# A change to a kernel

A Trainium2 kernel in Tile. Each change is traced through the code before it is run; then its result is given, and at the end why.

## The inputs

From the reference program:

~~~python
D_MODEL = 1024
BATCH = 1
SEQ = 512
DEPTH = 1
MIX_W = D_MODEL
RET_HEADS = 4
RET_V_W = MIX_W // 2
RET_VAL_DIM = RET_V_W // RET_HEADS
RET_KEY_DIM = RET_VAL_DIM // 2
RET_QK_W = RET_HEADS * RET_KEY_DIM
RET_CHUNK = 128
DIFF_HEADS = 4
DIFF_V_W = MIX_W - RET_V_W
DIFF_HEAD_DIM = DIFF_V_W // (2 * DIFF_HEADS)
DIFF_QK_W = DIFF_HEADS * 2 * DIFF_HEAD_DIM
Q_BLOCK = 128
IN_SIZES = (RET_QK_W, RET_QK_W, RET_V_W, RET_V_W, DIFF_QK_W, DIFF_QK_W, DIFF_V_W)
IN_W = sum(IN_SIZES)
REL_BUCKETS = 32
REL_MAX_DIST = 128
N_EXPERTS = 32
TOP_K = 4
D_FF = D_MODEL
SWIGLU_ALPHA = 1.702
SWIGLU_LIMIT = 7.0
MOE_BLOCK = 128
NORM_EPS = 1e-6
kernel_name = "hymba_style_retention_diffattn_moe_adaln"
_drawn_inputs = setup_inputs
def setup_inputs(seed: int = 0) -> dict:
    key = jax.random.key(seed)
    ks = jax.random.split(key, 22)
    D, E, F = D_MODEL, N_EXPERTS, D_FF
    nrm = lambda k, shape, s: jax.random.normal(k, shape, jnp.float32) * s
    return {
        "x": nrm(ks[0], (BATCH, SEQ, D), 1.0),
        "c": nrm(ks[1], (BATCH, D), 1.0),
        "w_ada": nrm(ks[2], (DEPTH, D, 6 * D), 0.5 * D ** -0.5),
        "b_ada": nrm(ks[3], (DEPTH, 6 * D), 0.01),
        "norm1_w": 1.0 + nrm(ks[4], (DEPTH, D), 0.02),
        "w_in": nrm(ks[5], (DEPTH, D, IN_W), D ** -0.5),
        "lam_q1": nrm(ks[6], (DEPTH, DIFF_HEAD_DIM), 0.1),
        "lam_k1": nrm(ks[7], (DEPTH, DIFF_HEAD_DIM), 0.1),
        "lam_q2": nrm(ks[8], (DEPTH, DIFF_HEAD_DIM), 0.1),
        "lam_k2": nrm(ks[9], (DEPTH, DIFF_HEAD_DIM), 0.1),
        "subln_w": 1.0 + nrm(ks[10], (DEPTH, 2 * DIFF_HEAD_DIM), 0.02),
        "rel_bias": nrm(ks[11], (REL_BUCKETS, DIFF_HEADS), 0.5),
        "w_out": nrm(ks[12], (DEPTH, MIX_W, D), MIX_W ** -0.5),
        "norm2_w": 1.0 + nrm(ks[13], (DEPTH, D), 0.02),
        "w_router": nrm(ks[14], (DEPTH, D, E), D ** -0.5),
        "b_router": nrm(ks[15], (DEPTH, E), 0.01),
        "w1": nrm(ks[16], (DEPTH, E, D, 2 * F), D ** -0.5),
        "b1": nrm(ks[17], (DEPTH, E, 2 * F), 0.01),
        "w2": nrm(ks[18], (DEPTH, E, F, D), F ** -0.5),
        "b2": nrm(ks[19], (DEPTH, E, D), 0.01),
        "normf_w": 1.0 + nrm(ks[20], (D,), 0.02),
    }
def setup_inputs(seed=0):
    import zlib
    import numpy as np
    out = dict(_drawn_inputs(seed))
    spreads = {}
    factors = {'b_ada': 3.231,
     'norm1_w': 6.033,
     'lam_q1': 200.0,
     'lam_k1': 4.813,
     'lam_q2': 3.669,
     'lam_k2': 8.0,
     'subln_w': 7.594,
     'norm2_w': 3.618,
     'b_router': 6.99,
     'b1': 8.0,
     'b2': 64.0,
     'normf_w': 24.526}
    for name, (base, spread) in spreads.items():
        noise = np.random.default_rng([zlib.crc32(name.encode()), seed]).standard_normal(out[name].shape)
        drawn = base * np.exp(spread * noise) if base else spread * noise
        out[name] = jnp.asarray(drawn.astype(out[name].dtype))
    for name, factor in factors.items():
        out[name] = (out[name] * factor).astype(out[name].dtype)
    return out
~~~

## The kernel

This version passes the check below. Parts that the changes do not touch are left out, as marked.

~~~python
import math
from contextlib import ExitStack
from itertools import chain
import numpy as np
import concourse.bass as bass
import concourse.tile as tile
from concourse import mybir
from concourse._compat import with_exitstack
F32 = mybir.dt.float32
F32R = mybir.dt.float32r
BF16 = mybir.dt.bfloat16
I32 = mybir.dt.int32
U32 = mybir.dt.uint32
AF = mybir.ActivationFunctionType
ALU = mybir.AluOpType
AX = mybir.AxisListType
P = 128
D = 1024
S = 512
NT = S // P
KT = D // P
E = 32
TOPK = 4
H = 4
EPS = 1e-6
LAM0 = 0.2
PAGE = 1024
NPAGES = 48
OFF = 4096.0
# ... lines 30 to 35 stand in the diff
        self.nc = nc
        self.at = (nc.sbuf_usable_end - NPAGES * PAGE * 4) // 32 * 32
        nc.sbuf_top = self.at
        self.tensors = {}
        self.freed = dict.fromkeys(range(NPAGES), 0)
        self.clock = 0
# ... lines 42 to 45 left out
    def n_pairs(self):
        return sum(q in self.freed and q + 1 in self.freed for q in range(0, NPAGES, 2))
    def find(self, n):
        step = min(n, 2)
        runs = [s for s in range(0, NPAGES - n + 1, step) if all(q in self.freed for q in range(s, s + n))]
# ... lines 51 to 59 left out
    def free(self, s, n):
        self.clock += 1
        for q in range(s, s + n):
            assert q not in self.freed
            self.freed[q] = self.clock
# ... lines 65 to 69 left out
class Buf:
    def __init__(self, mem, n):
        self.mem, self.n = mem, n
        self.s = mem.alloc(n)
    @property
    def ap(self):
        return self.mem.view(self.s, self.n, F32)
    @property
    def r(self):
        return self.mem.view(self.s, self.n, F32R)
    def free(self):
        self.mem.free(self.s, self.n)
class Stream:
    def __init__(self, nc, mem):
        self.nc, self.mem = nc, mem
        self.items = []
        self.bufs = {}
        self.next = 0
        self.keep = 0
        self.conv = None
    def add(self, src, pages, shape):
        self.items.append((src, pages, shape))
        return len(self.items) - 1
# ... lines 93 to 107 left out
    def pump(self):
        while self.next < len(self.items):
            n = self.items[self.next][1]
            if n == 0:
                self.issue()
                continue
            kept = self.keep
            if self.conv is not None:
                kept += 2 * (self.conv.ahead - len(self.conv.made))
            if self.mem.n_free - n < kept or self.mem.find(n) is None:
                return
            if self.conv is not None and self.conv.pairs and 2 * (self.mem.n_pairs - n // 2) < kept:
                return
            self.issue()
# ... lines 122 to 125 left out
    def done(self, i):
        self.bufs.pop(i).free()
        self.pump()
    def take(self, i):
        self.get(i)
        return self.bufs.pop(i)
def weave(main, side, n_main, n_side):
    done = 0
# ... lines 134 to 138 left out
    for _ in main:
        pass
    for _ in side:
        pass
def both(a, b, n):
    for i, _ in enumerate(a):
# ... lines 145 to 148 left out
class Engine:
    def __init__(self, tc, engine):
        self.tc, self.engine, self.pin = tc, engine, False
    def __getattr__(self, name):
        f = getattr(self.engine, name)
        def issue(*args, **kw):
            ins = f(*args, **kw)
            return self.tc.keep_in_program_order(ins) if self.pin else ins
        return issue
@with_exitstack
def decoder_layer(ctx, tc, t, out):
    nc = tc.nc
    pe, dve, act, pool = Engine(tc, nc.tensor), Engine(tc, nc.vector), Engine(tc, nc.scalar), nc.gpsimd
    cp = ctx.enter_context(tc.tile_pool(name="cp", bufs=1))
    pp = ctx.enter_context(tc.tile_pool(name="pp", bufs=1, space=bass.MemoryType.PSUM))
    dp = ctx.enter_context(tc.tile_pool(name="dp", bufs=1, space=bass.MemoryType.DRAM))
    mem = Pages(nc)
    ps = pp.tile([P, 8 * 512], F32, name="ps")
    def bank(b, n=1):
        return ps[:, b * 512:(b + n) * 512]
# ... lines 169 to 174 stand in the diff
    def ada_chunk(j, kp):
        src = w_ada[kp * 256:(kp + 1) * 256, j * D:(j + 1) * D].rearrange("(k p) n -> p k n", p=P)
        return st.add(src, 2, (2, D))
    def col_chunk(c0):
        return st.add(w_in[:, c0:c0 + 256].rearrange("(k p) n -> p k n", p=P), 2, (8, 256))
# ... lines 180 to 182 left out
    xs = [st.add(x[i * P:(i + 1) * P, :], 1, (D,)) for i in range(NT)]
    ada = {}
    win = {}
    for j in (1, 0):
        ada[j] = [(ada_chunk(j, i), (2 * i, 2 * i + 1)) for i in range(3)]
        ada[j] += [(st.add(w_ada[k * P:(k + 1) * P, j * D:(j + 1) * D], 1, (1, D)), (k,)) for k in (6, 7)]
    later = [(j, i) for j in (2, 3, 4, 5) for i in range(4)]
    def some_ada(n):
        for _ in range(n):
# ... lines 192 to 210 left out
    xs2 = [st.add(x[i * 256:(i + 1) * 256, :].rearrange("(k p) n -> p k n", p=P), 2, (2, D)) for i in range(2)]
    w1c, w2c = {}, {}
    for e in range(E + 1):
        if e < E:
            w1c[e] = [st.add(w1[e, k * P:(k + 1) * P, :], 2, (2 * D,)) for k in range(KT)]
        if e > 0:
            w2c[e - 1] = [
# ... lines 218 to 223 stand in the diff
    act.dma_start(vrow, t["p_vrow"])
    ident = cp.tile([P, P], F32, name="ident")
    act.dma_start(ident, t["c_ident"])
    lq = cp.tile([2, 2, 64], F32, name="lq")
    cst = cp.tile([P, 472], F32, name="cst")
    rb = cp.tile([E + 1, H], F32, name="rb")
    br = cp.tile([1, E], F32, name="br")
    wr = cp.tile([P, KT, E], F32, name="wr")
    ohb = Buf(mem, 2)
    oh = ohb.ap[0:E + 1, 0:640]
    def later_dma(dst, src):
        tc.keep_in_program_order(act.dma_start(dst, src))
# ... lines 236 to 244 left out
    iota1, tri, iota32, sel64 = cst[:, 0:128], cst[:, 128:256], cst[:, 256:288], cst[:, 288:352]
    ids = cst[:, 352:360]
    k4 = cst[:, 360:364]
    spare = cst[:, 366:368]
# ... lines 249 to 260 left out
        return bass.AP(tensor=src.tensor, offset=src.offset + r * D, ap=[[0, P], [1, D]])
    small = {}
    def sm(name, shape, dt=F32):
        if name not in small:
            small[name] = cp.tile(shape, dt, name=name)
        return small[name]
# ... lines 267 to 294 left out
    def ada_first(j, i):
# ... lines 296 to 298 left out
        for k, kk in enumerate(ks):
            for c in range(2 if kk == KT - 1 else 1):
                cs = slice(c * 512, (c + 1) * 512) if kk == KT - 1 else slice(0, D)
# ... lines 302 to 324 left out
        act.activation(xv, xv, AF.Copy, scale=xrs[:, i:i + 1])
# ... lines 326 to 353 left out
    class Conv:
# ... lines 355 to 357 left out
        def add(self, chunk, pick, shape, last):
            self.units.append((chunk, pick, shape, last))
            return len(self.units) - 1
        def make(self):
            chunk, pick, shape, last = self.units[self.next]
            raw = pick(st.get(chunk))
            b = Buf(mem, 2)
            hl = b.r.rearrange("p (h n) -> p h n", h=2)
            def v(i):
                return hl[:, i, :] if len(shape) == 1 else hl[:, i, :].rearrange("p (a b) -> p a b", a=shape[0])
            act.activation(v(0), raw, AF.Copy)
            ins = dve.tensor_tensor(v(1), raw, v(0).bitcast(F32), op=ALU.subtract)
            if last:
                st.done(chunk)
            self.made[self.next] = (b, v(0), v(1))
            self.next += 1
            return ins
        def get(self, u):
            while self.next <= u:
                self.make()
            return self.made[u][1:]
        def done(self, u):
            self.made.pop(u)[0].free()
        def run(self):
            while self.next < len(self.units) and len(self.made) < self.ahead:
                self.make()
    class Whole(Conv):
        pairs = True
        def run(self):
# ... lines 387 to 393 stand in the diff
            self.made[self.next] = ((h, b), h.r, b.r)
            self.next += 1
            return ins
        def done(self, u):
            for b in self.made.pop(u)[0]:
                b.free()
            st.pump()
    cv = Conv(3)
    st.conv = cv
# ... lines 403 to 423 left out
    def three(o, aH, aL, bH, bL, first, last):
        pe.matmul(o, aH, bH, start=first, stop=False)
        pe.matmul(o, aH, bL, start=False, stop=False)
        pe.matmul(o, aL, bH, start=False, stop=last)
    def proj_cols(name, i, b, evac):
        u = cu[name, i]
        wH, wL = cv.get(u)
# ... lines 431 to 440 left out
    def proj_rows(name, evac):
        for u4 in range(4):
            u = cu[name, u4]
            wH, wL = cv.get(u)
            for kk in range(2):
                k = 2 * u4 + kk
                for i in range(NT):
                    tt = slice(i * P, (i + 1) * P)
# ... lines 449 to 458 left out
    g1_row, sh2_row, a2_row, g2_row = (b.ap for b in rows)
    sh2T = sm("sh2T", [P, KT])
    lgc = sm("lgc", [P, E])
    def ada_row(j):
        a = acc_buf[j % 2].ap
        hb = Buf(mem, 1)
        aH, aL = hb.r, acc_buf[j % 2].r
        act.activation(aH, a, AF.Copy)
        dve.tensor_tensor(aL, a, aH.bitcast(F32), op=ALU.subtract)
        yield
        for n in range(2):
            cs = slice(n * 512, (n + 1) * 512)
# ... lines 471 to 503 left out
    st.keep = 2
# ... lines 505 to 528 left out
        dve.tensor_reduce(lsum, lprod, axis=AX.X, op=ALU.add)
# ... lines 530 to 541 left out
        later_dma(bands, bass.AP(tensor=band_dram.tensor, offset=band_dram.offset, ap=[[0, P], [1, H * 640]]))
        yield
        later_dma(biasv, bass.AP(tensor=bands.tensor, offset=bands.offset + 127,
                                     ap=[[H * 640 - 1, P], [640, H], [1, 512]]))
# ... lines 546 to 558 left out
        st.keep = 12
# ... lines 560 to 562 left out
    yy = [Buf(mem, 2) for _ in range(2)]
# ... lines 564 to 607 left out
    def diff_values(u):
# ... lines 609 to 613 left out
        if h == H - 1:
            act.activation(ydv[qt], bank(7), AF.Copy)
            rs = norm_heads(ydv[qt], qt % 2)
            for hh in range(H):
                cs = slice(hh * P, (hh + 1) * P)
# ... lines 619 to 630 left out
    def rope_evac(dst, o):
# ... lines 632 to 635 left out
        dve.tensor_tensor(dst, m1, m2, op=ALU.add)
# ... lines 637 to 639 left out
    def second_proj():
        for name, dst in (("qr", qrv), ("kr", krv)):
            for s in range(2):
                yield from proj_cols(name, s, s, lambda o, d=dst[:, s, :]: rope_evac(d, o))
        yield from proj_rows("vr", lambda i, o: act.activation(vrv[:, i, :], o, AF.Copy))
    st.keep = 0
# ... lines 646 to 651 stand in the diff
    decv = decay.ap.rearrange("p (h n) -> p h n", h=H)
    scb = [Buf(mem, 1), Buf(mem, 1)]
    def ret_scores(u):
        qt, h = divmod(u, H)
        b, r = bank(4 + u % 2), slice(64 * (h % 2), 64 * (h % 2) + 64)
# ... lines 657 to 662 left out
    def ret_values(u):
        qt, h = divmod(u, H)
        yb = bank(6 + qt % 2)
        for d in range(qt + 1):
            pe.matmul(yb[:, h * P:(h + 1) * P], scb[u % 2].ap[:, d * P:(d + 1) * P],
                      vrv[:, qt - d, h * P:(h + 1) * P], start=(d == 0), stop=(d == qt))
        if h == H - 1:
            rs = norm_heads(yb, qt % 2)
            for hh in range(H):
                cs = slice(hh * P, (hh + 1) * P)
# ... lines 673 to 682 left out
    cvo = Conv(3)
    for u in range(8):
        cvo.add(wo[u // 2], lambda r, s=u % 2: r.rearrange("p (k n) -> p k n", k=4)[:, 2 * s:2 * s + 2, :], (2, 512), u % 2 == 1)
    def last_proj():
        for i, _ in enumerate(proj_rows("gr", gate_evac)):
            if i > 5:
                cvo.make()
            yield
    st.keep = 6
    weave(last_proj(), both(ret_side(), ada_side((5,)), 3), 8, 25)
    acc_buf[1].free()
    for i in range(NT):
        dve.tensor_tensor(yrv[i], yrv[i], grv[:, i, :], op=ALU.mult)
    for b in [qr, kr, vr, gr, decay] + scb:
# ... lines 697 to 730 stand in the diff
        mH, mL = mHL[i].r[:, 0:D], mHL[i].r[:, D:2 * D]
        act.activation(mH[:, 0:512], bank(b), AF.Copy)
        act.activation(mH[:, 512:1024], bank(b + 1), AF.Copy, scale=subl)
        dve.tensor_tensor(mL[:, 0:512], bank(b), mH[:, 0:512].bitcast(F32), op=ALU.subtract)
        dve.scalar_tensor_tensor(mL[:, 512:1024], bank(b + 1), subl, mH[:, 512:1024].bitcast(F32),
                                 op0=ALU.mult, op1=ALU.subtract)
    n2rs = [sm(f"n2r{i}", [P, 1]) for i in range(NT)]
    n2s = sm("n2s", [P, NT, 2])
    def mix_bank(i, n):
        return bank(4 + i % 2 if n else i)
    def mix_unit(i, n, u):
        mH, mL = (mHL[i].r[:, h * D:(h + 1) * D].rearrange("p (k t) -> p k t", k=KT) for h in range(2))
        wH, wL = cvo.get(4 * n + u)
        for k in range(2 * u, 2 * u + 2):
            three(mix_bank(i, n), mH[:, k, :], mL[:, k, :], wH[:, k % 2, :], wL[:, k % 2, :], k == 0, k == KT - 1)
    def mix_sum(i, n):
        ss = n2s[:, i, :]
        b = mix_bank(i, n)
        cs = slice(n * 512, (n + 1) * 512)
        xv, tv = xt[i][:, cs], h2b[i].ap[:, cs]
        dve.tensor_tensor(tv, b, g1_row[:, cs], op=ALU.mult)
        dve.tensor_tensor(xv, xv, tv, op=ALU.add)
        act.activation(b, xv, AF.Square, accum_out=ss[:, n:n + 1])
        dve.tensor_tensor(tv, xv, a2_row[:, cs], op=ALU.mult)
        if n == 1:
            act.dma_start(x1_dram[i * P:(i + 1) * P, :], xt[i])
    def rsqrt_rows(i):
        ss = n2s[:, i, :]
        dve.tensor_tensor(ss[:, 0:1], ss[:, 0:1], ss[:, 1:2], op=ALU.add)
# ... lines 760 to 768 stand in the diff
            c0 = n * 512 + k * P
            pe.transpose(b[:, k * P:(k + 1) * P], h2b[i].ap[:, c0:c0 + P], ident)
        act.activation(h2T.ap[:, n * 512:(n + 1) * 512], b, AF.Copy)
    def logits(i, n):
        for k in range(4 * n, 4 * n + 4):
# ... lines 774 to 780 stand in the diff
        dve.tensor_copy(f4, i8[:, 0:TOPK])
        dve.tensor_tensor(o4s[:, i], iota32.unsqueeze(1).to_broadcast([P, TOPK, E]),
                          f4.unsqueeze(2).to_broadcast([P, TOPK, E]), op=ALU.is_equal)
        with nc.allow_low_precision("zeros and ones"):
            dve.tensor_reduce(Mb[:, i, :], o4s[:, i].rearrange("p k e -> p e k"), axis=AX.X, op=ALU.add)
    def places(i):
        pos = bank(1)[:, i * E:(i + 1) * E]
        for j in range(i):
            pe.matmul(pos, onesb, Mb[:, j, :], start=(j == 0), stop=False)
        pe.matmul(pos, trib, Mb[:, i, :], start=(i == 0), stop=True)
    def one_hot(i):
        pos = bank(1)[:, i * E:(i + 1) * E]
        dve.scalar_tensor_tensor(posm[:, i, :], pos, 1.0, Mb[:, i, :], op0=ALU.add, op1=ALU.mult)
        dve.tensor_scalar(OH[:, i, :], iota1, posm[:, i, 0:1], None, op0=ALU.is_equal)
    def norm_rows(i, n):
        cs = slice(n * 512, (n + 1) * 512)
        hv = h2b[i].ap
        dve.scalar_tensor_tensor(hv[:, cs], hv[:, cs], n2rs[i], sh2_row[:, cs], op0=ALU.mult, op1=ALU.add)
# ... lines 799 to 885 stand in the diff
    first_rows(last, range(KT))
# ... lines 887 to 918 stand in the diff
            cs = slice(n * 512, (n + 1) * 512)
            act.activation(hb.r[:, cs], bank(b + n), AF.Copy)
            dve.tensor_tensor(lb.r[:, cs], bank(b + n), hb.r[:, cs].bitcast(F32), op=ALU.subtract)
    def turn(src, hb, lb):
        for k in range(KT):
            pe.transpose(bank(4 + k // 4)[:, (k % 4) * P:(k % 4 + 1) * P], src[:, k * P:(k + 1) * P], ident)
        turned(4, hb, lb)
    def turn_hidden(hb, lb):
        src = sg.ap.rearrange("q (i p k) -> q i k p", i=4, k=2)
        for k in range(KT):
            pe.transpose(bank(4 + k // 4)[:, (k % 4) * P:(k % 4 + 1) * P], src[:, k // 2, k % 2, :], ident)
        turned(4, hb, lb)
    def parts(hb, lb, k):
        cs = slice(k * P, (k + 1) * P)
        return hb.r[:, cs], lb.r[:, cs]
    def w1_start(e):
        for n in range(4):
            h = n // 2
            pe.matmul(bank(n), selr[:, h * E + e:h * E + e + 1].to_broadcast([P, P]),
                      b12.r[:, n % 2 * 512:(n % 2 + 1) * 512], start=True, stop=False)
    def w1_unit(e, u):
        k = u // 2
        wH, wL = cm.get(u1[e][k])
# ... lines 942 to 951 stand in the diff
        swiglu_out(n, sg, ub)
    def swiglu_in(n, sg, ub):
        hid = bank(2 * n, 2).rearrange("p (f two) -> p f two", two=2)
        cs = slice(n * 512, (n + 1) * 512)
        act.activation(sg.ap[:, cs], hid[:, :, 0], AF.Silu, scale=ALPHA)
        dve.tensor_scalar(ub.ap[:, cs], hid[:, :, 1], -LIMIT + 1.0, LIMIT + 1.0, op0=ALU.max, op1=ALU.min)
    def swiglu_out(n, sg, ub):
        cs = slice(n * 512, (n + 1) * 512)
        dve.scalar_tensor_tensor(sg.ap[:, cs], sg.ap[:, cs], SILU_MAX, ub.ap[:, cs], op0=ALU.min, op1=ALU.mult)
    def w2_bank(e):
        return 6 if e < E - 1 else 0
    def w2_unit(e, u):
        wH, wL = cm.get(u2[e][u // 2])
        ah, al = parts(*((aH, aL) if e < E - 1 else (XH, XL)), u)
        for n in range(2):
            cs = slice(u % 2 * D + n * 512, u % 2 * D + (n + 1) * 512)
            three(bank(w2_bank(e) + n), ah, al, wH[:, cs], wL[:, cs], u == 0, u == KT - 1)
        if u % 2:
            cm.done(u2[e][u // 2])
            cm.run()
    def result_last(e):
        yt, yh, yl = Buf(mem, 1), Buf(mem, 1), Buf(mem, 1)
# ... lines 974 to 980 stand in the diff
    def combine(e, i):
        w = oht[e][:, i * P:(i + 1) * P]
        for n in range(2):
            for part in yhl[e]:
                pe.matmul(bank(2 * i + n), w, part.r[:, n * 512:(n + 1) * 512],
                          start=(e == E - LAST and part is yhl[e][0]), stop=(e == E - 1 and part is yhl[e][1]))
    sums = []
    def gather_sums():
        xt.append(Buf(mem, 1).ap)
        nc.sync.dma_start(xt[NT], spread(t["p_brow"], 5))
        for i in range(NT):
            xt[i] = Buf(mem, 1).ap
            nc.sync.dma_start(xt[i], x1_dram[i * P:(i + 1) * P, :])
            sums.append(Buf(mem, 1))
            pool.dma_start(sums[i].ap, y_dram[i * P:(i + 1) * P, :])
    def add_sums(i):
        dve.tensor_tensor(sums[i].ap, sums[i].ap, g2_row, op=ALU.mult)
# ... lines 998 to 1011 stand in the diff
        for n in range(2):
            pe.matmul(bank(o + n), gT[:, i * P:(i + 1) * P], b12.r[0:3 * E, D + n * 512:D + (n + 1) * 512],
                      start=True, stop=True)
        act.activation(b.ap, bank(o, 2), AF.Copy)
        act.dma_start(y_dram[i * P:(i + 1) * P, :], b.ap)
        b.free()
# ... lines 1018 to 1025 stand in the diff
    left = cp.tile([P, 3, E], F32, name="left")
    c3 = cp.tile([P, 3, E], F32, name="c3")
    def count_extra():
        cnt = bank(5)[:, 0:E]
        for i in range(NT):
            pe.matmul(cnt, onesb, Mb[:, i, :], start=(i == 0), stop=(i == NT - 1))
        for m in range(3):
            dve.tensor_scalar(left[:, m, :], cnt, float(P * (m + 1)), None, op0=ALU.is_gt)
        nx = sm("nx", [P, 1])
        dve.tensor_reduce(nx, left.rearrange("p m e -> p (m e)"), axis=AX.X, op=ALU.add)
        dve.tensor_copy(nextra, nx)
    def extra(h2e, XT, wk, se, ue, aT, ye, OHe, EX):
        OHt = OHe.ap[:, 0:512].rearrange("p (i s) -> p i s", i=NT)
        OGt = OHe.ap[:, 512:1024].rearrange("p (i s) -> p i s", i=NT)
        mx, ev, oe = sm("ex_mx", [P, 1]), sm("ex_ev", [P, 1]), EX.ap[:, 0:256].rearrange("p (n g e) -> p n g e", n=2, g=4)
        mm, mb = sm("ex_mm", [P, 3]), sm("ex_mb", [P, 1])
        tt, pv, gv = sm("t4", [P, TOPK, E]), sm("ex_p", [P, NT]), sm("ex_g", [P, NT])
# ... lines 1043 to 1047 left out
        dve.tensor_tensor(left, left, c3, op=ALU.subtract)
        pool.memset(oe, 0.0)
        for n in range(2):
            for g in range(2):
                dve.tensor_reduce(oe[:, n, 2 * g + n, :], c3.rearrange("p m e -> p e m"), axis=AX.X, op=ALU.add)
        dve.tensor_reduce(mm, c3, axis=AX.X, op=ALU.add)
        dve.tensor_tensor(mm, mm, k4[:, 1:4], op=ALU.mult)
        dve.tensor_reduce(mb, mm, axis=AX.X, op=ALU.add)
        dve.tensor_tensor(tt[:, 0, :], oe[:, 0, 0, :], iota32, op=ALU.mult)
        dve.tensor_reduce(ev, tt[:, 0, :], axis=AX.X, op=ALU.add)
        dve.tensor_scalar(ev, ev, float(D), None, op0=ALU.mult)
        dve.tensor_scalar(off, rows8, ev, None, op0=ALU.add)
        dve.tensor_copy(offi, off)
        oeb = oe[:, 0, 0, :].unsqueeze(1).to_broadcast([P, NT, E])
        dve.tensor_tensor(tt, posm, oeb, op=ALU.mult)
# ... lines 1063 to 1070 stand in the diff
            dve.tensor_scalar(OGt[:, i, :], OHt[:, i, :], gv[:, i:i + 1], None, op0=ALU.mult)
        for n in range(2):
            pe.transpose(bank(6 + n)[:, 0:P], oe[:, n].rearrange("p g e -> p (g e)"), ident)
            act.activation(oeT[:, n, :], bank(6 + n)[:, 0:P], AF.Copy)
        for k in range(KT):
# ... lines 1076 to 1078 left out
        act.activation(XT.ap, bank(4, 2), AF.Copy)
        for k in range(KT):
            w = wk[k % 2]
            pool.indirect_dma_start(out=w.ap, out_offset=None, in_=t["w1"].rearrange("l e d f -> (l e d) f"),
                                    in_offset=bass.IndirectOffsetOnAxis(ap=offi[:, k:k + 1], axis=0),
                                    bounds_check=E * D - 1, oob_is_err=False)
            for n in range(4):
                cs = slice(n * 512, (n + 1) * 512)
# ... lines 1087 to 1095 left out
        for k in range(KT):
            w = wk[k % 2].ap[:, 0:D]
            pool.indirect_dma_start(out=w, out_offset=None, in_=t["w2"].rearrange("l e f d -> (l e f) d"),
                                    in_offset=bass.IndirectOffsetOnAxis(ap=offi[:, k:k + 1], axis=0),
                                    bounds_check=E * D - 1, oob_is_err=False)
            for n in range(2):
                cs = slice(n * 512, (n + 1) * 512)
                pe.matmul(bank(6 + n), aT.ap[:, k * P:(k + 1) * P], w[:, cs], start=(k == 0), stop=(k == KT - 1))
        act.activation(ye.ap, bank(6, 2), AF.Copy, scale=1.0 / ALPHA)
        for i in range(NT):
            pe.transpose(bank(4)[:, i * P:(i + 1) * P], OGt[:, i, :], ident)
        act.activation(OHe.ap[:, 0:512], bank(4), AF.Copy)
        for i in range(NT):
            b = 2 * (i % 2)
            for n in range(2):
                pe.matmul(bank(b + n), OHt[:, i, :], ye.ap[:, n * 512:(n + 1) * 512], start=True, stop=True)
# ... lines 1112 to 1117 stand in the diff
    for e in range(E + 1):
        if e < E:
# ... lines 1120 to 1147 stand in the diff
            for u in range(8):
# ... lines 1149 to 1154 stand in the diff
                    turn_hidden(XH, XL)
                if e == E - LAST + 1 and u >= 4:
                    add_sums(u - 4)
            if e - 1 >= E - LAST:
                result_last(e - 1)
            else:
                result(e - 1)
            if e == E - LAST:
                gather_sums()
        else:
            for n in range(2):
                swiglu_in(n, sg, ub)
            for i in range(2, NT):
# ... lines 1168 to 1179 stand in the diff
    n3s, n3r = ([sm(f"n3{c}{h}", [P, 2]) for h in range(2)] for c in "sr")
    def finish(add):
        for i in range(NT):
            if add:
                dve.tensor_tensor(xt[i], xt[i], bank(2 * i, 2), op=ALU.add)
# ... lines 1185 to 1187 left out
        for h in range(2):
            rsqrt(n3r[h], n3s[h], 2 + h, 1.0 / D)
        for i in range(NT):
# ... lines 1191 to 1193 left out
            elif i == 1:
                act.activation(ob[i].ap, xn[i].ap, AF.Copy, scale=rs)
# ... lines 1196 to 1279 left out
~~~

## The check

Each version is built for the chip and then run in the instruction-level simulator with its race detector on. The run must end, and the outputs must be finite and agree with the reference within bounds. A version can fail by a data race, a semaphore race, a deadlock, NaN or inf, wrong values, a read of memory that it has not written, or a refusal by the build. The simulator fills memory that was never written with NaN and refuses most reads of bytes that still belong to an earlier tile. Tile gives a tile its slot at its first write; tiles of one tag take their slots in the order in which the code first writes them, while other ready work may be reordered; a deadlock over slots is found when the kernel is built. The race detector takes semaphore waits and drains, with what follows from them, as order. Queue order serves between TensorE's matmuls and transposes, except in the row-tile case below; on another engine it does not order a compute instruction's write after an earlier compute instruction's read, whatever the distance. It also counts as data races, when nothing orders them, two engines on one PSUM bank and 32-partition quadrant, reads included; two matmuls from different row tiles of one tiling mode into one bank and quadrant; and two Pool instructions in which different Q7 cores both read or both write the same 16 partitions, the cores being counted from each operand's start partition. A wait on an engine's compute instruction covers its earlier compute instructions. Most reads of SBUF or PSUM bytes last written under another tensor's name are refused, padding included.

## Change 1, to the kernel above

~~~diff
--- before.py
+++ after.py
@@ -30,6 +30,7 @@
 LIMIT = 7.0
 ALPHA = 1.702
 LAST = 2
+PLAIN = (5, 7)
 SILU_MAX = ALPHA * LIMIT / (1.0 + math.exp(-ALPHA * LIMIT))
 class Pages:
     def __init__(self, nc):
@@ -169,6 +170,7 @@
     h2_dram = dp.tile([S, D], F32, name="h2_dram")
     x1_dram = dp.tile([S, D], F32, name="x1_dram")
     y_dram = dp.tile([S, D], F32, name="y_dram")
+    tab = [dp.tile([P * E, 2], F32, name=f"tab{i}") for i in range(NT)]
     w_ada, w_in, w_out, w1, w2 = t["w_ada"][0], t["w_in"][0], t["w_out"][0], t["w1"][0], t["w2"][0]
     x = t["x"][0]
     st = Stream(nc, mem)
@@ -218,6 +220,11 @@
                 st.add(w2[e - 1, i * 256:(i + 1) * 256, :].rearrange("(p k) n -> p (k n)", k=2), 2, (2 * D,))
                 for i in range(4)
             ]
+    zero = Buf(mem, 1)
+    pool.memset(zero.ap[:, 0:2 * E], 0.0)
+    for i in range(NT):
+        pool.dma_start(tab[i].rearrange("(s e) t -> s (e t)", e=E), zero.ap[:, 0:2 * E])
+    zero.free()
     st.keep = 16
     st.pump()
     vrow = cp.tile([33, P], F32, name="vrow")
@@ -387,7 +394,12 @@
             while self.next < len(self.units) and len(self.made) < self.ahead and mem.find(2) is not None:
                 self.make()
         def make(self):
-            b = st.take(self.units[self.next][0])
+            chunk, _, _, split = self.units[self.next]
+            b = st.take(chunk)
+            if not split:
+                self.made[self.next] = ((b,), None, None)
+                self.next += 1
+                return
             h = Buf(mem, 2)
             act.activation(h.r, b.ap, AF.Copy)
             ins = dve.tensor_tensor(b.r, b.ap, h.r.bitcast(F32), op=ALU.subtract)
@@ -646,6 +658,13 @@
     weave(second_proj(), diff_side(), 16, 43)
     for b in [qd, kd, vd, bias, rope, rtmp] + spb + aab:
         b.free()
+    b12, braw = Buf(mem, 2), Buf(mem, 2)
+    act.dma_start(braw.ap, t["p_b12"])
+    odd = braw.ap[:, 0:D].rearrange("p (n two) -> p n two", two=2)[:, :, 1]
+    dve.tensor_scalar(odd, odd, 1.0, None, op0=ALU.add)
+    act.activation(b12.r, braw.ap, AF.Copy)
+    dve.tensor_tensor(b12.r[64:128, :], braw.ap[64:128, :], b12.r[64:128, :].bitcast(F32), op=ALU.subtract)
+    braw.free()
     gr, decay = Buf(mem, 2), Buf(mem, 2)
     grv = gr.ap.rearrange("p (i n) -> p i n", i=NT)
     act.dma_start(decay.ap, t["c_decay"])
@@ -697,34 +716,23 @@
         b.free()
     hH.free()
     hL.free()
-    b12, braw = Buf(mem, 2), Buf(mem, 2)
-    act.dma_start(braw.ap, t["p_b12"])
-    def biases():
-        raw, part = braw.ap, b12.r
-        odd = raw[:, 0:D].rearrange("p (n two) -> p n two", two=2)[:, :, 1]
-        dve.tensor_scalar(odd, odd, 1.0, None, op0=ALU.add)
-        act.activation(part, raw, AF.Copy)
-        dve.tensor_tensor(part[64:128, :], raw[64:128, :], part[64:128, :].bitcast(F32), op=ALU.subtract)
-        braw.free()
     xp = [st.take(i) for i in xs2]
     xt = [xp[i // 2].ap[:, i % 2 * D:(i % 2 + 1) * D] for i in range(NT)]
-    mHL = [Buf(mem, 2) for _ in range(NT)]
-    h2T = Buf(mem, 1)
-    h2b = [Buf(mem, 1) for _ in range(NT)]
-    Xg = [Buf(mem, 1) for _ in range(2)]
-    for b in Xg:
-        pool.memset(b.ap, 0.0)
-    st.conv = cvo
-    st.keep = 6
-    cvo.ahead = 4
-    cvo.run()
-    VAL = cp.tile([P, NT, E, 4], F32R, name="VAL")
+    mHL = {}
+    st.conv = None
+    st.keep = NPAGES
+    cvo.ahead = 8
+    gg = cp.tile([P, NT, E], F32, name="gg")
+    pay = cp.tile([P, NT, TOPK, 2], F32, name="pay")
+    idr = cp.tile([P, NT, 4], F32R, name="idr")
     posm = cp.tile([P, NT, E], F32, name="posm")
     Mb = cp.tile([P, NT, E], BF16, name="Mb")
     for i in range(NT):
-        dve.tensor_copy(VAL[:, i, :, 0], ids[:, i:i + 1].to_broadcast([P, E]))
+        dve.tensor_copy(idr[:, i, :], ids[:, i:i + 1].to_broadcast([P, 4]))
+        dve.tensor_copy(pay[:, i, :, 0], ids[:, i:i + 1].to_broadcast([P, TOPK]))
     def mix_turn(i):
-        b = 4 + 2 * (i % 2)
+        b = (4, 6, 6, 2)[i]
+        mHL[i] = Buf(mem, 2)
         for n, y in enumerate((yrv, ydv)):
             for h in range(H):
                 pe.transpose(bank(b + n)[:, h * P:(h + 1) * P], y[i][:, h * P:(h + 1) * P], ident)
@@ -760,9 +768,13 @@
         rsqrt(n2rs[i], ss[:, 0:1], i % 2, 1.0 / D)
     OH = cp.tile([P, NT, P], F32R, name="OH")
     m8s = cp.tile([P, NT, 8], F32, name="m8s")
-    chosen = Buf(mem, 1)
-    o4s = chosen.ap[:, 0:512].rearrange("p (i k e) -> p i k e", i=NT, k=TOPK)
-    t4s = chosen.ap[:, 512:1024].rearrange("p (i k e) -> p i k e", i=NT, k=TOPK)
+    f4s = cp.tile([P, NT, TOPK], F32, name="f4s")
+    chosen = None
+    o4s = t4s = None
+    def chosen_views():
+        nonlocal chosen, o4s, t4s
+        chosen = Buf(mem, 1)
+        o4s, t4s = (chosen.ap[:, n * 512:(n + 1) * 512].rearrange("p (i k e) -> p i k e", i=NT, k=TOPK) for n in range(2))
     def turn_rows(i, n):
         b = bank(2 + n if i == NT - 1 else 6 + n)
         for k in range(4):
@@ -774,7 +786,7 @@
             pe.matmul(bank(0)[:, i * E:(i + 1) * E], h2T.ap[:, k * P:(k + 1) * P], wr[:, k, :],
                       start=(k == 0), stop=(k == KT - 1))
     def choose(i):
-        lgs, i8, f4 = sm("lgs", [P, E]), sm("i8", [P, 8], U32), sm("f4", [P, TOPK])
+        lgs, i8, f4 = sm("lgs", [P, E]), sm("i8", [P, 8], U32), f4s[:, i, :]
         dve.scalar_tensor_tensor(lgs, bank(0)[:, i * E:(i + 1) * E], n2rs[i], lgc, op0=ALU.mult, op1=ALU.add)
         dve.max(m8s[:, i, :], lgs)
         dve.max_index(i8, m8s[:, i, :], lgs)
@@ -799,87 +811,146 @@
         if n == 1:
             act.dma_start(h2_dram[i * P:(i + 1) * P, :], hv)
     def all_gates():
-        dve.tensor_tensor(VAL[:, :, :, 1], ids[:, 4:8].unsqueeze(2).to_broadcast([P, NT, E]), posm, op=ALU.subtract)
         g4, es = sm("g4", [P, NT, TOPK]), sm("es", [P, NT])
+        at, dst = sm("at", [P, NT, TOPK]), sm("dst", [P, NT, TOPK], U32)
+        dve.tensor_tensor(t4s, o4s, posm.unsqueeze(2).to_broadcast([P, NT, TOPK, E]), op=ALU.mult)
+        dve.tensor_reduce(at, t4s, axis=AX.X, op=ALU.add)
+        dve.scalar_tensor_tensor(at, at, float(E), f4s, op0=ALU.mult, op1=ALU.add)
+        dve.tensor_scalar(dst, at, -float(E), None, op0=ALU.add)
         dve.tensor_tensor(g4, m8s[:, :, 0:TOPK], m8s[:, :, 0:1].to_broadcast([P, NT, TOPK]), op=ALU.subtract)
         act.activation(g4, g4, AF.Exp)
         dve.tensor_reduce(es, g4, axis=AX.X, op=ALU.add)
         dve.reciprocal(es, es)
         dve.tensor_tensor(g4, g4, es.unsqueeze(2).to_broadcast([P, NT, TOPK]), op=ALU.mult)
+        dve.tensor_scalar(pay[:, :, :, 1], g4, 1.0 / ALPHA, None, op0=ALU.mult)
+        for k in range(TOPK):
+            for i in range(NT):
+                pool.indirect_dma_start(out=tab[i], out_offset=bass.IndirectOffsetOnAxis(ap=dst[:, i, k:k + 1], axis=0),
+                                        in_=pay[:, i, k, :], in_offset=None, bounds_check=P * E - 1, oob_is_err=False)
         dve.tensor_tensor(t4s, o4s, g4.unsqueeze(3).to_broadcast([P, NT, TOPK, E]), op=ALU.mult)
-        gg = o4s[:, :, 0, :]
         dve.tensor_reduce(gg, t4s.rearrange("p i k e -> p i e k"), axis=AX.X, op=ALU.add)
-        dve.tensor_copy(VAL[:, :, :, 2], gg)
-        dve.tensor_tensor(VAL[:, :, :, 3], gg, VAL[:, :, :, 2].bitcast(F32), op=ALU.subtract)
         chosen.free()
+        for i in range(NT):
+            pool.dma_start(tabs[:, i, :], tab[i].rearrange("(s e) t -> s (e t)", e=E))
+    tabs = cp.tile([P, NT, 2 * E], F32, name="tabs")
+    rowi = cp.tile([P, E], U32, name="rowi")
+    gates = tabs[:, 0, :].rearrange("p (e t) -> p e t", t=2)[:, :, 1]
+    def sum_tables():
+        dve.tensor_tensor(tabs[:, 0:2, :], tabs[:, 0:2, :], tabs[:, 2:4, :], op=ALU.add)
+        dve.tensor_tensor(tabs[:, 0, :], tabs[:, 0, :], tabs[:, 1, :], op=ALU.add)
+        dve.tensor_scalar(rowi, tabs[:, 0, :].rearrange("p (e t) -> p e t", t=2)[:, :, 0], OFF, None, op0=ALU.add)
     def first_rows(i, ks):
         for k in ks:
             pe.matmul(bank(6 + k // 4)[:, (k % 4) * P:(k % 4 + 1) * P], h2b[i].ap[:, k * P:(k + 1) * P],
                       OH[:, i, :].bitcast(F32), start=(i == 0 and k % 4 == 0), stop=(i == NT - 1 and k % 4 == 3))
-    cm = Whole(5)
+    cm = Whole(3)
     u1, u2 = {}, {}
     for e in range(E + 1):
         if e < E:
-            u1[e] = [cm.add(c, None, None, True) for c in w1c[e]]
+            u1[e] = [cm.add(c, None, (), e > 0 or k not in PLAIN) for k, c in enumerate(w1c[e])]
         if e > 0:
-            u2[e - 1] = [cm.add(c, None, None, True) for c in w2c[e - 1]]
-    for i in range(NT):
-        mix_turn(i)
-        mix_unit(i, 0, 0)
-        if i % 2 == 1:
-            yy[i // 2].free()
-    cvo.done(0)
+            u2[e - 1] = [cm.add(c, None, (), True) for c in w2c[e - 1]]
+    pe.pin = dve.pin = act.pin = True
+    last = NT - 1
+    mix_turn(0)
+    mix_turn(1)
+    yy[0].free()
     cvo.run()
-    for u in range(1, 4):
-        for i in range(NT):
+    for u in range(4):
+        for i in (0, 1):
             mix_unit(i, 0, u)
+    h2T = Buf(mem, 1)
+    h2b = [Buf(mem, 1) for _ in range(NT)]
+    mix_sum(0, 0)
+    mix_sum(1, 0)
+    mix_turn(2)
+    mix_turn(3)
+    yy[1].free()
+    for u in range(4):
+        mix_unit(0, 1, u)
+    mHL[0].free()
+    mix_sum(0, 1)
+    rsqrt_rows(0)
+    for u in range(4):
+        mix_unit(1, 1, u)
+        if u == 2:
+            turn_rows(0, 0)
+            turn_rows(0, 1)
+    mHL[1].free()
+    Xg = [Buf(mem, 1) for _ in range(2)]
+    for b in Xg:
+        pool.memset(b.ap, 0.0)
+    chosen_views()
+    st.conv = cm
+    st.keep = 10
+    st.pump()
+    logits(0, 0)
+    logits(0, 1)
+    mix_sum(1, 1)
+    xp[0].free()
+    rsqrt_rows(1)
+    choose(0)
+    norm_rows(0, 0)
+    norm_rows(0, 1)
+    for u in range(4):
+        mix_unit(2, 0, u)
+        if u == 1:
+            turn_rows(1, 0)
+            turn_rows(1, 1)
+        if u == 2:
+            logits(1, 0)
+            logits(1, 1)
+    choose(1)
+    norm_rows(1, 0)
+    norm_rows(1, 1)
+    mix_sum(2, 0)
+    cm.make()
+    for u in range(4):
+        mix_unit(2, 1, u)
+        if u == 1:
+            places(0)
+            places(1)
+    mHL[2].free()
+    one_hot(0)
+    one_hot(1)
+    mix_sum(2, 1)
+    rsqrt_rows(2)
+    for u in range(4):
+        mix_unit(last, 0, u)
         cvo.done(u)
-        cvo.run()
-    pe.pin = dve.pin = act.pin = True
-    biases()
-    cm.make()
-    for i in range(NT):
-        mix_sum(i, 0)
-    for i in range(NT):
-        for u in range(4):
-            mix_unit(i, 1, u)
-            if i == NT - 1:
-                cvo.done(4 + u)
-            if i == 0 and u == 2:
-                st.conv = cm
-                st.keep = 10
-                st.pump()
-            if u == 0 and i > 1:
-                places(i - 2)
-                one_hot(i - 2)
-            if u == 1 and i > 0:
-                rsqrt_rows(i - 1)
-                turn_rows(i - 1, 0)
-                turn_rows(i - 1, 1)
-                norm_rows(i - 1, 0)
-                norm_rows(i - 1, 1)
-            if u == 2 and i > 0:
-                logits(i - 1, 0)
-                logits(i - 1, 1)
-                choose(i - 1)
-        mHL[i].free()
-        mix_sum(i, 1)
-        if i % 2 == 1:
-            xp[i // 2].free()
-        st.pump()
-    last = NT - 1
-    turn_rows(last, 0)
-    first_rows(0, range(KT))
+        if u == 1:
+            turn_rows(2, 0)
+            turn_rows(2, 1)
+        if u == 2:
+            logits(2, 0)
+            logits(2, 1)
+    st.pump()
+    choose(2)
+    mix_sum(last, 0)
+    norm_rows(2, 0)
+    norm_rows(2, 1)
+    for u in range(4):
+        mix_unit(last, 1, u)
+        cvo.done(4 + u)
+        if u == 1:
+            places(2)
+        if u == 2:
+            turn_rows(last, 0)
+            first_rows(0, range(KT))
+    mHL[last].free()
     logits(last, 0)
+    st.pump()
+    one_hot(2)
+    mix_sum(last, 1)
+    xp[1].free()
+    rsqrt_rows(last)
     first_rows(1, range(KT))
-    places(last - 1)
     turn_rows(last, 1)
-    rsqrt_rows(last)
-    one_hot(last - 1)
     logits(last, 1)
-    first_rows(2, range(KT))
     choose(last)
+    first_rows(2, range(4))
     places(last)
+    first_rows(2, range(4, KT))
     norm_rows(last, 0)
     one_hot(last)
     norm_rows(last, 1)
@@ -887,32 +958,30 @@
     h2T.free()
     st.pump()
     st.keep = 0
-    XH, XL, aH, aL, sg, ub, XH1, XL1 = (Buf(mem, 1) for _ in range(8))
+    XH, XL, aH, aL, sg, ub, XH1, XL1, XF, OHx = (Buf(mem, 1) for _ in range(10))
     yb = Buf(mem, 1)
-    idx = [cp.tile([P, 2], U32, name=f"idx{i}") for i in range(6)]
-    gate = [cp.tile([P, 1], F32, name=f"gate{i}") for i in range(6)]
+    idx = [cp.tile([P, 1], U32, name=f"idx{i}") for i in range(2)]
     oht = {}
     yhl = {}
+    def one_hots(e):
+        return OHx.r[:, e % 2 * 512:(e % 2 + 1) * 512].rearrange("p (i s) -> p i s", i=NT)
     def place(e):
-        dve.tensor_tensor(OH, iota1.unsqueeze(1).to_broadcast([P, NT, P]),
+        dve.tensor_tensor(one_hots(e), iota1.unsqueeze(1).to_broadcast([P, NT, P]),
                           posm[:, :, e:e + 1].to_broadcast([P, NT, P]), op=ALU.is_equal)
-    def index(e):
-        o = bank(4)[:, 0:4]
+    def look_up(e):
         for i in range(NT):
-            pe.matmul(o, OH[:, i, :], VAL[:, i, e, :], start=(i == 0), stop=(i == NT - 1))
-        dve.tensor_tensor(idx[e % 6], o[:, 0:2], spare, op=ALU.add)
-        gs = sm("gs", [P, 2])
-        dve.tensor_copy(gs, o[:, 2:4])
-        dve.tensor_scalar(gate[e % 6], gs[:, 0:1], gs[:, 1:2], 1.0 / ALPHA, op0=ALU.add, op1=ALU.mult)
-        if e == 0:
-            return
-        if e >= E - LAST:
-            for i in range(NT):
-                pe.transpose(bank(5)[:, i * P:(i + 1) * P], OH[:, i, :].bitcast(F32), ident)
-            oht[e] = Buf(mem, 1).r[:, 0:512]
-            act.activation(oht[e], bank(5), AF.Copy)
+            pe.matmul(bank(4)[:, 0:4], one_hots(e)[:, i, :], idr[:, i, :], start=(i == 0), stop=(i == NT - 1))
+    def turn_places(e):
+        for i in range(NT):
+            pe.transpose(bank(5)[:, i * P:(i + 1) * P], one_hots(e)[:, i, :].bitcast(F32), ident)
+        oht[e] = Buf(mem, 1).r[:, 0:512]
+        act.activation(oht[e], bank(5), AF.Copy)
+    def take_rows(e):
+        if e < 3:
+            dve.tensor_scalar(idx[e % 2], bank(4)[:, 0:1], OFF, None, op0=ALU.add)
+        at = idx[e % 2] if e < 3 else rowi[:, e:e + 1]
         pool.indirect_dma_start(out=Xg[e % 2].ap, out_offset=None, in_=h2_dram,
-                                in_offset=bass.IndirectOffsetOnAxis(ap=idx[e % 6][:, 0:1], axis=0),
+                                in_offset=bass.IndirectOffsetOnAxis(ap=at, axis=0),
                                 bounds_check=S - 1, oob_is_err=False)
     def turned(b, hb, lb):
         for n in range(2):
@@ -942,10 +1011,14 @@
         xh, xl = parts(*((XH1, XL1) if e == 1 else (XH, XL)), k)
         for n in range(2 * (u % 2), 2 * (u % 2) + 2):
             cs = slice(n * 512, (n + 1) * 512)
-            three(bank(n), xh, xl, wH[:, cs], wL[:, cs], False, k == KT - 1)
+            if wH is None:
+                w = cm.made[u1[e][k]][0][0].ap
+                pe.matmul(bank(n), XF.ap[:, k * P:(k + 1) * P], w[:, cs], start=False, stop=(k == KT - 1))
+            else:
+                three(bank(n), xh, xl, wH[:, cs], wL[:, cs], False, k == KT - 1)
         if u % 2:
             cm.done(u1[e][k])
-            if e > 0 or u < 15:
+            if e > 0 or u < 13:
                 cm.run()
     def swiglu(n, sg, ub):
         swiglu_in(n, sg, ub)
@@ -974,7 +1047,7 @@
         yhl[e] = (yh, yl)
         for n in range(2):
             cs = slice(n * 512, (n + 1) * 512)
-            dve.scalar_tensor_tensor(yt.ap[:, cs], bank(w2_bank(e) + n), gate[e % 6], g2_row[:, cs], op0=ALU.mult, op1=ALU.mult)
+            dve.scalar_tensor_tensor(yt.ap[:, cs], bank(w2_bank(e) + n), gates[:, e:e + 1], g2_row[:, cs], op0=ALU.mult, op1=ALU.mult)
             act.activation(yh.r[:, cs], yt.ap[:, cs], AF.Copy)
             dve.tensor_tensor(yl.r[:, cs], yt.ap[:, cs], yh.r[:, cs].bitcast(F32), op=ALU.subtract)
         yt.free()
@@ -998,14 +1071,14 @@
         dve.tensor_tensor(xt[i], xt[i], sums[i].ap, op=ALU.add)
         sums[i].free()
     gb = Buf(mem, 1)
-    gc = gb.ap[:, 0:NT * 3 * E].rearrange("p (i c e) -> p i c e", i=NT, c=3)
     gT = gb.r[0:3 * E, 512:512 + S]
     def gates_turned():
-        g = VAL[:, :, :, 2:4].bitcast(F32)
-        dve.tensor_copy(gc[:, :, 0:2, :], g.rearrange("p i e c -> p i c e"))
-        dve.tensor_copy(gc[:, :, 2, :], g[:, :, :, 0])
+        gr_ = gb.r[:, 0:NT * 3 * E].rearrange("p (i c e) -> p i c e", i=NT, c=3)
+        dve.tensor_copy(gr_[:, :, 0, :], gg)
+        dve.tensor_tensor(gr_[:, :, 1, :], gg, gr_[:, :, 0, :].bitcast(F32), op=ALU.subtract)
+        dve.tensor_copy(gr_[:, :, 2, :], gr_[:, :, 0, :].bitcast(F32))
         for i in range(NT):
-            pe.transpose(bank(6)[0:3 * E, i * P:(i + 1) * P], gc[:, i].rearrange("p c e -> p (c e)"), ident)
+            pe.transpose(bank(6)[0:3 * E, i * P:(i + 1) * P], gr_[:, i].rearrange("p c e -> p (c e)").bitcast(F32), ident)
         act.activation(gT, bank(6)[0:3 * E, :], AF.Copy)
     def first_sums(i):
         b, o = Buf(mem, 1), 6 - 2 * (i % 2)
@@ -1018,8 +1091,8 @@
         if i == NT - 1:
             gb.free()
     def result(e):
-        act.activation(yb.ap, bank(6, 2), AF.Copy, scale=gate[e % 6])
-        pool.indirect_dma_start(out=y_dram, out_offset=bass.IndirectOffsetOnAxis(ap=idx[e % 6][:, 1:2], axis=0),
+        act.activation(yb.ap, bank(6, 2), AF.Copy, scale=gates[:, e:e + 1])
+        pool.indirect_dma_start(out=y_dram, out_offset=bass.IndirectOffsetOnAxis(ap=rowi[:, e:e + 1], axis=0),
                                 in_=yb.ap, in_offset=None, bounds_check=S - 1, oob_is_err=False,
                                 compute_op=ALU.add)
     nextra = cp.tile([P, 1], I32, name="nextra")
@@ -1063,8 +1136,7 @@
         dve.tensor_reduce(pv, tt, axis=AX.X, op=ALU.add)
         dve.tensor_scalar(mb, mb, float(-P), None, op0=ALU.mult)
         dve.tensor_scalar(pv, pv, mb, None, op0=ALU.add)
-        dve.tensor_tensor(tt, VAL[:, :, :, 2].bitcast(F32), VAL[:, :, :, 3].bitcast(F32), op=ALU.add)
-        dve.tensor_tensor(tt, tt, oeb, op=ALU.mult)
+        dve.tensor_tensor(tt, gg, oeb, op=ALU.mult)
         dve.tensor_reduce(gv, tt, axis=AX.X, op=ALU.add)
         for i in range(NT):
             dve.tensor_scalar(OHt[:, i, :], iota1, pv[:, i:i + 1], None, op0=ALU.is_equal)
@@ -1112,6 +1184,8 @@
             dve.tensor_tensor(ue.ap, bank(b, 2), g2_row, op=ALU.mult)
             dve.tensor_tensor(xt[i], xt[i], ue.ap, op=ALU.add)
     turned(6, XH, XL)
+    for k in PLAIN:
+        act.activation(XF.ap[:, k * P:(k + 1) * P], bank(6 + k // 4)[:, k % 4 * P:(k % 4 + 1) * P], AF.Copy)
     for b in h2b + rows[0:3]:
         b.free()
     st.pump()
@@ -1120,28 +1194,38 @@
             w1_start(e)
             if e == 0:
                 cm.make()
-                all_gates()
+                place(1)
             if e == E - LAST - 1:
                 st.keep = 12
             for u in range(16):
                 w1_unit(e, u)
                 if u == 2 and e > 0:
                     turn_hidden(aH, aL)
-                if u == 0 and 0 < e and e + 2 < E:
-                    place(e + 2)
-                    index(e + 2)
+                if u == 0 and 1 < e < E - 2:
+                    take_rows(e + 2)
+                if E - LAST <= e + 2 < E:
+                    if u == 4:
+                        place(e + 2)
+                    if u == 10:
+                        turn_places(e + 2)
                 if e == 0:
-                    if u in (4, 6, 9):
-                        n = (4, 6, 9).index(u)
-                        index(n)
-                        if n < 2:
-                            place(n + 1)
+                    if u == 2:
+                        look_up(1)
+                    if u == 3:
+                        take_rows(1)
+                    if u == 5:
+                        all_gates()
+                    if u == 6:
+                        place(2)
+                    if u == 9:
+                        look_up(2)
                     if u == 10:
+                        take_rows(2)
+                    if u == 11:
+                        turn(Xg[1].ap, XH1, XL1)
+                    if u == 12:
                         gates_turned()
-                    if u == 11:
                         count_extra()
-                    if u == 12:
-                        turn(Xg[1].ap, XH1, XL1)
                     if u in (13, 14):
                         first_sums(u - 13)
         if e > 0:
@@ -1149,6 +1233,9 @@
                 w2_unit(e - 1, u)
                 if e < E and u in (0, 1):
                     swiglu(u, sg, ub)
+                if e == 1 and u == 4:
+                    sum_tables()
+                    take_rows(3)
                 if u == 2 and e + 1 < E:
                     turn(Xg[(e + 1) % 2].ap, XH, XL)
                 if u == 4 and e == E - 1:
@@ -1168,12 +1255,14 @@
                 first_sums(i)
             for n in range(2):
                 swiglu_out(n, sg, ub)
+            cm.ahead = 5
             cm.run()
         if e == 1:
-            XH1.free()
-            XL1.free()
+            for b in (XH1, XL1, XF):
+                b.free()
             st.pump()
-    for b in [XH, XL, aH, aL, sg, ub, yb] + Xg:
+    pe.pin = dve.pin = act.pin = False
+    for b in [XH, XL, aH, aL, sg, ub, yb, OHx] + Xg:
         b.free()
     ob = [Buf(mem, 1) for _ in range(NT)]
     xn = [Buf(mem, 1) for _ in range(2)]
~~~

### Trace

1. The hunks in order:
- `PLAIN = (5, 7)` is added.
- Four DRAM tiles `tab[i]` of [4096, 2] are added.
- A page `zero` zeroes the tables through Pool DMAs.
- `Whole.make` gets an unsplit branch.
- `b12`/`braw` move ahead of `gr, decay`.
- `VAL` is replaced by `gg`, `pay` and `idr`.
- `mHL`, `h2T`, `h2b`, `Xg` and `chosen` are allocated later, and `mix_turn` takes banks (4, 6, 6, 2).
- `all_gates` scatters into the tables, and `sum_tables` builds `gates` and `rowi`.
- The mix/router schedule is unrolled.
- `index` splits into `look_up`, `turn_places` and `take_rows`, with pages `XF` and `OHx`.
- The w1 loop, bias gates, `extra` and final frees follow.

2. Are the tables fully written before they are read? `zero.ap[:, 0:2 * E]` is 64 floats on 128 partitions. `"(s e) t -> s (e t)"` of [4096, 2] is [128, 64], so every byte is covered. The memset writes exactly the columns the DMA reads. Freeing the page afterwards only permits reuse; the dependency remains tracked.

3. Scatter addresses. `o4s * posm` summed over E gives the one-based slot of choice k. `at*E + expert - E` gives `(slot-1)*32 + expert`. Slot 1, expert 0 gives 0; slot 128, expert 31 gives 4095, equal to `P * E - 1`. Slot 129 gives at least 4096 and is dropped, which leaves it to the extra pass. Could a row repeat inside one DMA? For fixed (i, k) two tokens on one expert have different slots, so in-range indices are unique, as the Trainium skill requires of an indirect scatter. The payload is two floats, matching the row width.

4. Table sum. `places` counts across row tiles, so each (slot, expert) is nonzero in at most one `tab[i]`. Adding halves 0:2 and 2:4, then 0 and 1, covers all four. An empty slot gives id 0, so `rowi` is 4096, above `S - 1`, and gate 0. A full slot gives token id if `ids` holds token minus OFF. The host constants are not printed; the name OFF and the use of `spare` are consistent with that. All values are integers far below 2^24. `pay[..., 1]` carries 1/ALPHA, as the old `gate` did, and `gg` stays unscaled for biases and `extra`.

5. Is `rowi` written before use? At e=1 the w2 loop calls `sum_tables()` at u=4, and `result(0)` comes after u=7. `take_rows(3)` follows it directly. Experts 1 and 2 use `idx` from bank 4: `look_up(1)` at u=2, `take_rows(1)` at u=3, `look_up(2)` at u=9, `take_rows(2)` at u=10. `place(1)` precedes the loop and `place(2)` is at u=6, into the other half of `OHx`.

6. `Xg` rotation. Expert 1 is in Xg[1], turned at e=0 u=11. Expert 2 is in Xg[0], turned at e=1 u=2. Expert 3 goes into Xg[1] at e=1 u=4, after its last reader. For e=2, `take_rows(4)` refills Xg[0], already turned. The last is e=29, `take_rows(31)`. Rows skipped by the bound hold zero or old finite rows, with gate 0.

7. PSUM in the mix. `mix_turn(0)` uses 4,5 and `mix_turn(1)` 6,7. `mix_turn(2)` reuses 6,7 after evacuation, and `mix_turn(3)` takes 2,3 before `mix_unit(2,0)` starts in 2. Is `logits(0,·)` in bank 0 harmful? `mix_sum(0,0)` has finished with that bank in program order. Later `start` flags there clear bits, not data, and no group is open: `logits(last,0)` to `logits(last,1)` has no bank-0 matmul between. `places` in bank 1 follows `mix_sum(1,0)`, and each call is a complete group. `first_rows(0)` opens 6,7 after `turn_rows(2)`; `turn_rows(last)` uses 2,3, so those groups survive.

8. Router data order. `turn_rows(i)` precedes `norm_rows(i)` for all four i, so the transpose sees unnormalised rows. The single `h2T` is overwritten for i+1 only after `logits(i)`. `places(0)` and `places(1)` follow both chooses; `places(2)` follows `choose(2)`. `chosen_views()` rebinds through `nonlocal` before `choose(0)`.

9. Unsplit weights. `made` holds `((b,), None, None)`, so `wH is None` selects `b.ap`. XF columns 5 and 7 are copied from `bank(6 + k // 4)`, which is bank 7, columns 1 and 3; exactly those are read. Both operands are F32, and accumulation continues the opened banks with start=False. `done` loops over the one-element tuple. XF is freed after e=1.

10. Pages. Before the ten-buffer allocation, `pump` keeps 10 + 2·(3−1) = 14 pages, as seven pairs. The new need is 10 + `yb` + `gb` = 12, which fits. Before `cm.make()` seven more pages are freed and a pump keeps 4. For `first_sums` at u=13 and 14: `run` stops after u=11, so at u=13 `made` is at most 2 and the pump keeps 2 pages; one is needed.

11. Could `oht` fail at e=28? Steady single pages are g2, XH, XL, aH, aL, sg, ub, yb, two Xg and OHx, plus b12. The allocator's body is left out. If singles fill pairs, the freed partners of single pages still in use leave lone pages that two-page chunks cannot take, and those serve `oht[30]`. `oht[31]` comes with keep 12. The early mix holds 16 pages of `cvo` output; a count at `chosen_views` gives about 38 known live pages of 48, while stream holdings are bounded by the earlier keep of 6 plus about twenty freed pages.

12. `cp` space. VAL (2048 bytes), the six `idx` and six `gate` (384 padded), `f4` and `gs` go. `gg` 512, `pay` 128, `idr` 64, `f4s` 64, `tabs` 1024, `rowi` 128, `at` 64, `dst` 64 and two `idx` 64 come. The total shrinks.

13. Bias gates. `gr_` writes hi, lo, hi as F32R in columns 0–383 and `gT` uses 512–1023, so nothing overlaps. b12 rows 64–127 still get the low part. `turn_places` uses bank 5 at u=10, after `turn_hidden` at u=2 has been evacuated. Both `place` calls at u=4 write a half of OHx last read long before.

14. Weighing. No fault is found on the printed lines. The riskiest new access is the scatter and read-back through `tab`, closed by the full zeroing, unique slots and the tracked DRAM reads into `tabs`. The residual risk is page allocation in unprinted lines. The forecast is a pass.

Verdict before the run: it passes the check (chance of passing: 77 in 100).

### Result

The version passed the check. It also gave the right result on a Trainium2 chip.

## Why change 1 passed

A near version read memory that it had not written, or went out of bounds:

~~~text
RuntimeError: Attempt to read data for sbuf tensor page_22_1_2180 (id: 139) accessed memory that's potentially conflicting with
  - part_22_1_2181 (line 69, id: 140)
~~~

From that version to this one:

~~~diff
--- before.py
+++ after.py
@@ -1072,13 +1072,12 @@
         sums[i].free()
     gb = Buf(mem, 1)
-    gc = gb.ap[:, 0:NT * 3 * E].rearrange("p (i c e) -> p i c e", i=NT, c=3)
     gT = gb.r[0:3 * E, 512:512 + S]
     def gates_turned():
         gr_ = gb.r[:, 0:NT * 3 * E].rearrange("p (i c e) -> p i c e", i=NT, c=3)
         dve.tensor_copy(gr_[:, :, 0, :], gg)
-        dve.tensor_tensor(gr_[:, :, 1, :], gg, gc[:, :, 0, :], op=ALU.subtract)
-        dve.tensor_copy(gr_[:, :, 2, :], gc[:, :, 0, :])
+        dve.tensor_tensor(gr_[:, :, 1, :], gg, gr_[:, :, 0, :].bitcast(F32), op=ALU.subtract)
+        dve.tensor_copy(gr_[:, :, 2, :], gr_[:, :, 0, :].bitcast(F32))
         for i in range(NT):
-            pe.transpose(bank(6)[0:3 * E, i * P:(i + 1) * P], gc[:, i].rearrange("p c e -> p (c e)"), ident)
+            pe.transpose(bank(6)[0:3 * E, i * P:(i + 1) * P], gr_[:, i].rearrange("p c e -> p (c e)").bitcast(F32), ident)
         act.activation(gT, bank(6)[0:3 * E, :], AF.Copy)
     def first_sums(i):
@@ -1222,7 +1221,7 @@
                         look_up(2)
                     if u == 10:
+                        take_rows(2)
+                    if u == 11:
                         turn(Xg[1].ap, XH1, XL1)
-                    if u == 11:
-                        take_rows(2)
                     if u == 12:
                         gates_turned()
~~~

The easiest place to break was `gates_turned`. Page `gb` has two tensors over the same bytes: `Buf.ap` views it as F32 and `Buf.r` as F32R. The change now writes the gates rounded, through `gr_ = gb.r[...]`, and must then read them back for the low part, the repeated high part and the transposes. The deciding rule comes from the check and the message: most reads of bytes last written under another tensor's name are refused.

All reads here stay on the written name: `gr_[:, :, 0, :].bitcast(F32)` feeds the subtraction and the second copy, and `gr_[:, i]...bitcast(F32)` feeds `pe.transpose`. A bitcast changes the dtype and keeps the tensor. `gT` is also cut from `gb.r`, so its later readers match as well.

The near version wrote through `gr_` but read through `gc = gb.ap[...]`. Its message names a read of `page_22_1_2180` over bytes of `part_22_1_2181`, one page under two names; the pair is likely the first `gc[:, :, 0, :]` read after the copy of `gg`. In the kernel before the change `gc` was both written and read by `gc`, which protected it. The other differing lines swap `turn(Xg[1].ap, XH1, XL1)` and `take_rows(2)`; those do not touch `gb`, though both use bank 4.

The trace in hindsight. The forecast was right. The recount agrees: 14 pages kept, 12 needed, 38 known live pages, and 2112 bytes added to `cp` against 2496 removed. Step 13 came nearest to the deciding lines: it saw that `gr_` writes "as F32R in columns 0–383" and tested overlap with `gT` only. It never tested under which name the columns are read back, so the risk shown by the near run stayed unclosed. Step 14 ranked the `tab` scatter as the riskiest access instead. Step 11 rested on the unprinted allocator body and step 4 on unprinted `ids` constants; the passing run settles both for this version.

To carry over. When a change makes a scratch page be written through its F32R view, follow every later read of those bytes and check that it goes through the same tensor, by bitcast if F32 is wanted, rather than through the F32 view of the page.
